# Two-layer transformer with three attention branches and grouped routed experts

A Trainium2 kernel in raw Bass, and a series of changes to it. Each change is traced through the code, then its result is given.

Five engine programs run a loop over `DEPTH` layers. The sync engine streams weight units into four `raw` slots; the scalar engine makes the high part `w_hi`, the vector engine the remainder `w_lo`, and the tensor engine multiplies such pairs into PSUM. The first part of a layer projects, rotates and attends in three branches, with one `rope_tmp` buffer shared by nine rotations. The second part routes tokens and runs four expert groups per pass from `before` to `end`; both counts are read from `rounds` by `value_load`, and each group step q adds its result to `xt`. All order between engines, and much of it within the vector engine, comes from counting semaphores, most of whose thresholds grow with `layer` or q.

## The inputs

The reference program's inputs, by name, type and shape:

~~~text
x: float32 [1, 256, 1024]
positions: int32 [1, 256]
g_mix: float32 [2, 1024]
w_in: float32 [2, 1024, 6560]
g_q_lat: float32 [2, 256]
w_uq: float32 [2, 256, 384]
g_kv_lat: float32 [2, 128]
w_ukv: float32 [2, 128, 512]
w_branch: float32 [2, 3, 256, 1024]
w_out: float32 [2, 1024, 1024]
g_ffn: float32 [2, 1024]
w_group_router: float32 [2, 1024, 4]
b_group_router: float32 [2, 4]
w_expert_router: float32 [2, 1024, 16]
b_expert_router: float32 [2, 16]
w_gate: float32 [2, 16, 1024, 256]
w_up: float32 [2, 16, 1024, 256]
w_down: float32 [2, 16, 256, 1024]
g_final: float32 [1024]
~~~

## The kernel

This version passes the check below. Parts that the changes do not touch are left out, as marked.

~~~python
import numpy as np
D_MODEL = 1024
SEQ = 256
DEPTH = 2
HEAD = 64
THETA = 10000.0
EPS = 1e-6
NEG = -1e30
P = 128
TILES = SEQ // P
CHUNKS = D_MODEL // P
BRANCHES = 3
WIDTH = D_MODEL // 4
HEADS = WIDTH // HEAD
NOPE, ROPE = 64, 32
MLA_QK = NOPE + ROPE
GROUPS, PER_GROUP = 4, 4
EXPERTS = GROUPS * PER_GROUP
DIL = ((128, 1), (512, 4), (2048, 16))
UNIT = CHUNKS * WIDTH
RAW_SLOTS = 4
SPLIT_SLOTS = 3
MIX = ["sbq", "sbk", "sbv", "cq", "ckv", "kr", "d0q", "d0k", "d0v", "uq", "ukv",
       "d1q", "d1k", "d1v", "d2q", "d2k", "d2v"]
MIX += [f"gate{i}" for i in range(12)] + [f"branch{n}" for n in range(3)] + [f"out{i}" for i in range(4)]
FILL = {"ckv": CHUNKS * 128, "kr": CHUNKS * MLA_QK, "uq": 2 * HEADS * MLA_QK, "ukv": 512}
MIX_UNITS = len(MIX)
MOE = ["A0", "B0", "A1", "B1", "D0", "A2", "B2", "D1", "A3", "B3", "D2", "D3"]
GROUP_UNITS = len(MOE)
MOE_UNITS = GROUPS * GROUP_UNITS
assert MIX_UNITS % RAW_SLOTS == MIX_UNITS % SPLIT_SLOTS == 0
assert GROUP_UNITS % RAW_SLOTS == GROUP_UNITS % SPLIT_SLOTS == 0
PJ = [(f"norm{c}", "dve") for c in range(4)]
# ... lines 34 to 42 left out
PJ_INDEX = {name: i for i, (name, _) in enumerate(PJ)}
PJ_BANKS = 3
PJ_TOTAL = {who: sum(w == who for _, w in PJ) for who in ("act", "dve")}
LAST_FILL = [{"uq": "uq1", "ukv": "ukvv"}.get(name, f"{name}_3" if name[:6] == "branch" else name)
             for name in MIX[:-4]]
ROTATIONS = ["sw_kr", "sw_d0q", "sw_d0k", "sw_mq0", "sw_mq1", "sw_d1q", "sw_d1k", "sw_d2q", "sw_d2k"]
JOBS = [("mla", h, None) for h in range(HEADS)] + [("dil", h, b) for h in range(HEADS) for b in range(2)]
CONST = {}
# ... lines 51 to 57 left out
CONST_COLS = _at
PARAM = {"g_mix": (0, 8), "g_ffn": (8, 16), "g_q": (16, 18), "g_kv": (18, 19), "router": (19, 179),
         "bias": (179, 199)}
PARAM_COLS = 199
DVE_LAYER_STEPS = 74
DVE_GROUP_STEPS = 4
ACT_LAYER_STEPS = 2
def build(nc, x, positions, mix_weights, moe_weights, params, g_final, constants, out):
# ... lines 66 to 69 left out
    ALU, ACT, AX = mybir.AluOpType, mybir.ActivationFunctionType, mybir.AxisListType
    cursor = [(nc.sbuf_base + 63) // 64 * 64]
    def place(name, shape, dtype=F32, at=None):
        size = 4 * int(np.prod(shape[1:]))
        if at is None:
            at = cursor[0]
            cursor[0] += (size + 31) // 32 * 32
        return nc.alloc_sbuf_tensor_at(name, shape, dtype, offset=at), at
# ... lines 78 to 143 left out
    slot_of, _ = place("slot_of", [P, TILES * GROUPS])
    gl, _ = place("gl", [P, TILES, GROUPS])
    el, _ = place("el", [P, TILES, EXPERTS])
    r1, _ = place("r1", [P, TILES, EXPERTS])
    r2, _ = place("r2", [P, TILES, EXPERTS])
    hot1, _ = place("hot1", [P, TILES, EXPERTS])
    hot2, _ = place("hot2", [P, TILES, EXPERTS])
    ghot, _ = place("ghot", [P, TILES, GROUPS])
    g1, _ = place("g1", [P, TILES, GROUPS])
    assert max(end_mix, cursor[0]) <= nc.sbuf_usable_end, (end_mix, cursor[0], nc.sbuf_usable_end)
    def const(name, rows=P):
        a, b = CONST[name]
        return cst[0:rows, a:b]
    def param(name):
        a, b = PARAM[name]
        return par[:, a:b]
    ctx = ExitStack()
    with ctx:
        ps = ctx.enter_context(nc.psum_tensor("ps", [P, 8, 512], F32))
        def sem(name):
            return ctx.enter_context(nc.semaphore(name))
        OV = ps[:, 3, :]
        SC = ps[:, 4:6, :].rearrange("p b n -> p (b n)")
        TR = ps[:, 6:8, :].rearrange("p b n -> p (b n)")
        GU = [ps[:, 0, :], ps[:, 1, :]]
        GU2 = ps[:, 0:2, :].rearrange("p b n -> p (b n)")
        HT = [ps[:, 2, 0:256], ps[:, 3, 0:256]]
        TR2 = ps[:, 6:8, 0:256]
        def alone(eng, sem_, value):
            eng.wait_ge(sem_, value)
            eng.sem_inc(waits_carried, 1)
        def two(ap):
            return ap.rearrange("p (b n) -> p b n", b=2)
        def pj(name):
            return ps[:, PJ_INDEX[name] % PJ_BANKS, :]
        weights_landed = [sem(f"weights_landed{s}") for s in range(RAW_SLOTS)]
        x_landed, const_landed, params_landed = sem("x_landed"), sem("const_landed"), sem("params_landed")
        pos_landed, gfin_landed, out_stored = sem("pos_landed"), sem("gfin_landed"), sem("out_stored")
        split_hi, split_lo = sem("split_hi"), sem("split_lo")
        out_used, a_used, d_used = sem("out_used"), sem("a_used"), sem("d_used")
# ... lines 184 to 188 left out
        params_ready = sem("params_ready")
        squares_ready, rstd_ready, hn_ready, pool_chain = (sem("squares_ready"), sem("rstd_ready"),
                                                           sem("hn_ready"), sem("pool_chain"))
        hT_hi_ready, hT_ready = sem("hT_hi_ready"), sem("hT_ready")
# ... lines 193 to 197 left out
        lat_normed, lat_hi_ready, lat_ready = sem("lat_normed"), sem("lat_hi_ready"), sem("lat_ready")
        roped = sem("roped")
        sc_full, max_ready, exp_ready, probs_ready = (sem("sc_full"), sem("max_ready"),
                                                      sem("exp_ready"), sem("probs_ready"))
# ... lines 202 to 205 left out
        mix_full, x_mixed = sem("mix_full"), sem("x_mixed")
        route_max, route_exp, ghot_ready, routed = (sem("route_max"), sem("route_exp"),
                                                    sem("ghot_ready"), sem("routed"))
        sel_ready, gather_full, selT_ready, xgf_ready = (sem("sel_ready"), sem("gather_full"),
                                                         sem("selT_ready"), sem("xgf_ready"))
        xg_hi_ready, xg_ready = sem("xg_hi_ready"), sem("xg_ready")
        gu_full, th_ready, hid_ready, ht_full = sem("gu_full"), sem("th_ready"), sem("hid_ready"), sem("ht_full")
        hidT_hi_ready, hidT_ready = sem("hidT_hi_ready"), sem("hidT_ready")
        y_full, y_hi_ready, y_ready, scatter_full, x_moe = (sem("y_full"), sem("y_hi_ready"), sem("y_ready"),
                                                            sem("scatter_full"), sem("x_moe"))
        out_ready, waits_carried = sem("out_ready"), sem("waits_carried")
        block = ctx.enter_context(nc.Block())
        def slot_width(n):
            return FILL.get(MIX[n], UNIT) if n < MIX_UNITS else UNIT
        def pj_emptied(name):
            i = PJ_INDEX[name]
            who = PJ[i][1]
            return who, sum(w == who for _, w in PJ[:i + 1])
        def spans(h, b, kind):
            if kind == "mla":
                return [(0, 0, 128, None), (1, 128, 256, None)]
            w = 128 * (b + 1)
            return [(b, g * w, w, g) for g in range(3)]
        @block.sync
        def _(sp):
            def load(n, slot, src, width):
                sp.wait_ge(split_lo, n + 1)
                sp.dma_start(raw[:, slot, 0:width], src).then_inc(weights_landed[slot], 16)
            sp.sem_inc(split_lo, RAW_SLOTS)
            with sp.Fori(0, DEPTH) as layer:
                alone(sp, routed, layer + 1)
                before = sp.value_load(rounds[0:1, 0:1], min_val=0, max_val=2 * DEPTH)
                first = sp.snap(layer * MIX_UNITS + before * MOE_UNITS)
                for u in range(MIX_UNITS):
                    load(first + u, u % RAW_SLOTS, mix_weights[layer, u, :, 0:slot_width(u)], slot_width(u))
                first = sp.snap((layer + 1) * MIX_UNITS + before * MOE_UNITS)
                for u in range(GROUP_UNITS):
                    load(first + u, u % RAW_SLOTS, moe_weights[layer, 0, u], UNIT)
                with sp.Fori(1, GROUPS) as g:
                    base = sp.snap(first + g * GROUP_UNITS)
                    for u in range(GROUP_UNITS):
                        load(base + u, u % RAW_SLOTS, moe_weights[layer, g, u], UNIT)
                alone(sp, routed, layer + 2)
                end = sp.value_load(rounds[0:1, 0:1], min_val=0, max_val=2 * DEPTH)
                with sp.If(end - before - 1):
                    with sp.Fori(0, GROUPS) as g:
                        base = sp.snap(first + MOE_UNITS + g * GROUP_UNITS)
                        for u in range(GROUP_UNITS):
                            load(base + u, u % RAW_SLOTS, moe_weights[layer, g, u], UNIT)
            end = sp.value_load(rounds[0:1, 0:1], min_val=0, max_val=2 * DEPTH)
            last = sp.snap(DEPTH * MIX_UNITS + end * MOE_UNITS)
            for u in range(SPLIT_SLOTS):
                load(last + u, u, mix_weights[0, u, :, 0:16], 16)
            sp.wait_ge(out_ready, 1)
            sp.dma_start(out.rearrange("(t p) d -> p t d", p=P), hn[:, :, :]).then_inc(out_stored, 16)
            sp.wait_ge(out_stored, 16)
            for s in range(RAW_SLOTS):
                sp.wait_ge(weights_landed[s], 16)
        @block.scalar
        def _(act):
            def split(u, width=UNIT):
                slot, out_slot = u % RAW_SLOTS, u % SPLIT_SLOTS
                act.wait_ge(weights_landed[slot], 16 * (landed + u // RAW_SLOTS + 1))
                act.activation(w_hi[:, out_slot, 0:width], raw[:, slot, 0:width], ACT.Copy).then_inc(split_hi, 1)
            act.dma_start(xt[:, :, :], x.rearrange("(t p) d -> p t d", p=P)).then_inc(x_landed, 16)
            act.dma_start(cst[:, :], constants).then_inc(const_landed, 16)
            act.dma_start(pos_i[:, :], positions.broadcast_to([P, SEQ])).then_inc(pos_landed, 16)
            act.dma_start(all_params[:, :, :], params.rearrange("l p n -> p l n")).then_inc(params_landed, 16)
# ... lines 274 to 276 left out
                act.activation(rope[name][:, :], turns[:, :], ACT.Sin).then_inc(sin_done, 1)
            landed = 0
            for u in range(SPLIT_SLOTS):
                split(u)
            def squares():
                for t in range(TILES):
                    act.activation(hn[:, t, :], xt[:, t, :], ACT.Square,
                                   accum_out=stat[:, t:t + 1]).then_inc(squares_ready, 1)
            act.wait_ge(x_landed, 16)
            with act.Fori(0, DEPTH) as layer:
                alone(act, routed, layer + 1)
                before = act.value_load(rounds[0:1, 0:1], min_val=0, max_val=2 * DEPTH)
                landed = act.snap(layer * (MIX_UNITS // RAW_SLOTS) + before * (MOE_UNITS // RAW_SLOTS))
                def full(name):
                    act.wait_ge(pj_full, layer * len(PJ) + PJ_INDEX[name] + 1)
                def after(u):
                    if u < MIX_UNITS - 4:
                        full(LAST_FILL[u])
                    elif u < MIX_UNITS - 1:
                        act.wait_ge(out_used, layer * 3 + u - (MIX_UNITS - 4) + 1)
                    else:
                        act.wait_ge(mix_full, layer + 1)
                    split(u + SPLIT_SLOTS, slot_width(u + SPLIT_SLOTS))
                def copy(name, dst, src=None):
                    full(name)
                    act.activation(dst, pj(name) if src is None else src, ACT.Copy).then_inc(pj_act, 1)
                act.wait_ge(x_moe, before * GROUPS)
                squares()
                for c in range(4):
                    act.wait_ge(pj_dve, layer * PJ_TOTAL["dve"] + c + 1)
                    act.activation(hT_hi[:, 2 * c:2 * c + 2, :], hTf[:, 2 * c:2 * c + 2, :],
                                   ACT.Copy).then_inc(hT_hi_ready, 1)
                after(0)
                copy("sbq", sbq[:, :, :])
                after(1)
                copy("sbk", sbk[:, :, :])
# ... lines 313 to 354 left out
                def exps(j):
                    kind, h, b = JOBS[j]
                    act.wait_ge(max_ready, layer * len(JOBS) + j + 1)
                    rows = ((0, 128), (128, 384)) if kind == "mla" else ((0, 384 * (b + 1)),)
                    for i, (lo, hi) in enumerate(rows):
                        ins = act.activation(probs[:, j % 2, lo:hi], probs[:, j % 2, lo:hi], ACT.Exp,
                                             bias=stat[:, 8 + 4 * (j % 2) + i:9 + 4 * (j % 2) + i],
                                             accum_out=stat[:, 16 + 4 * (j % 2) + i:17 + 4 * (j % 2) + i])
                    ins.then_inc(exp_ready, 1)
                def out_of_transposes(j):
                    kind, h, b = JOBS[j]
                    n = 6 if b == 1 else 3
                    act.wait_ge(tr_full, layer * len(JOBS) + j + 1)
                    if j == HEADS:
                        act.wait_ge(ov_full, layer * BRANCHES + 2)
                    elif j >= 1:
                        act.wait_ge(av_done, layer * (len(JOBS) - 2) + j - (j > HEADS))
                    act.activation(pT[:, 0:n, :], TR[:, 0:128 * n], ACT.Copy).then_inc(pT_ready, 1)
                for i in range(12):
# ... lines 374 to 393 left out
                    act.activation(m_hi[:, 2 * j:2 * j + 2, :], merged[:, 2 * j:2 * j + 2, :], ACT.Copy,
                                   scale=0.5).then_inc(m_hi_ready, 1)
                for u in range(32, 36):
                    after(u)
                act.wait_ge(x_mixed, layer + 1)
                squares()
                act.wait_ge(route_max, layer + 1)
                ins = act.activation(g1[:, :, :], g1[:, :, :], ACT.Exp)
                act.activation(stat[:, 36:38], stat[:, 36:38], ACT.Exp).then_inc(route_exp, 1)
                alone(act, routed, layer + 2)
                end = act.value_load(rounds[0:1, 0:1], min_val=0, max_val=2 * DEPTH)
                with act.Fori(before, end) as r:
                    with act.Fori(0, GROUPS) as g:
                        q = act.snap(r * GROUPS + g)
                        landed = act.snap((layer + 1) * (MIX_UNITS // RAW_SLOTS) + q * (GROUP_UNITS // RAW_SLOTS))
                        act.wait_ge(gather_full, q + 1)
                        act.activation(selT[:, :, :], SC[:, 0:256], ACT.Copy).then_inc(selT_ready, 1)
                        act.wait_ge(xgf_ready, q + 1)
                        act.activation(xg_hi[:, :, :], xgf[:, :, :], ACT.Copy).then_inc(xg_hi_ready, 1)
                        def tanh(e):
                            act.wait_ge(gu_full, q * PER_GROUP + e + 1)
                            act.activation(th[:, e % 2, :], GU[e % 2][:, 0:WIDTH], ACT.Tanh,
                                           scale=0.5).then_inc(th_ready, 1)
                        def hidT(e):
                            act.wait_ge(ht_full, q * PER_GROUP + e + 1)
                            act.activation(hidT_hi[:, e % 2, :, :], HT[e % 2], ACT.Copy).then_inc(hidT_hi_ready, 1)
# ... lines 420 to 427 left out
                            elif name[0] == "B":
                                act.wait_ge(gu_full, q * PER_GROUP + e + 1)
                            elif e < 3:
                                act.wait_ge(d_used, q * 3 + e + 1)
                            else:
                                act.wait_ge(y_full, q + 1)
                            split(u + SPLIT_SLOTS)
                        act.wait_ge(y_full, q + 1)
                        act.activation(y_hi[:, :], SC[:, :], ACT.Copy).then_inc(y_hi_ready, 1)
            act.wait_ge(x_moe, end * GROUPS)
            squares()
        @block.gpsimd
        def _(pool):
            def rsqrt(out_, in_, exponent):
                return pool.tensor_tensor(out_, in_, exponent, ALU.pow)
            def norm_rstd(n):
                alone(pool, squares_ready, TILES * (n + 1))
                pool.tensor_scalar(stat[:, 2:4], stat[:, 0:2], 1.0 / D_MODEL, EPS, ALU.mult,
                                   ALU.add).then_inc(pool_chain, 1)
                pool.wait_ge(pool_chain, n + 1)
                rsqrt(stat[:, 4:6], stat[:, 2:4], const("minus_half")).then_inc(rstd_ready, 1)
            pool.wait_ge(const_landed, 16)
            with pool.Fori(0, DEPTH) as layer:
                norm_rstd(layer * 2)
                pool.wait_ge(lat_var, layer + 1)
                half = const("minus_half")[:, 0:1].broadcast_to([P, SEQ])
                rsqrt(lat_rs[:, 0, :], lat_rs[:, 0, :], half)
                rsqrt(lat_rs[:, 1, :], lat_rs[:, 1, :], half).then_inc(lat_rstd, 1)
                norm_rstd(layer * 2 + 1)
            norm_rstd(2 * DEPTH)
        @block.vector
        def _(dve):
            steps = {"layer": 0, "group": 0, "pass": 0}
            def link(ins, base):
                steps["layer"] += 1
                ins.then_inc(dve_chain, 1)
                dve.wait_ge(dve_chain, base + steps["layer"])
            def glink(ins):
                steps["group"] += 1
                ins.then_inc(dve_gchain, 1)
                dve.wait_ge(dve_gchain, q * DVE_GROUP_STEPS + steps["group"])
            setup = [0]
            def slink(ins):
                setup[0] += 1
                ins.then_inc(setup_chain, 1)
                dve.wait_ge(setup_chain, setup[0])
            def split(n, u, width=UNIT):
                dve.wait_ge(split_hi, n + 1)
                slot = u % SPLIT_SLOTS
                dve.tensor_tensor(w_lo[:, slot, 0:width], raw[:, u % RAW_SLOTS, 0:width],
                                  w_hi[:, slot, 0:width].bitcast(F32), ALU.subtract).then_inc(split_lo, 1)
            slink(dve.memset(rounds_f[:, :], 0.0))
            dve.tensor_copy(rounds[:, :], rounds_f[:, :]).then_inc(routed, 1)
            dve.wait_ge(pos_landed, 16)
            dve.wait_ge(const_landed, 16)
            slink(dve.tensor_copy(pos_f[:, :], pos_i[:, :]))
            two_pi = 2 * np.pi
# ... lines 485 to 502 left out
            dve.wait_ge(params_landed, 16)
            dve.wait_ge(sin_done, 4)
            def normed(n):
                dve.wait_ge(rstd_ready, n + 1)
                for t in range(TILES):
                    ins = dve.tensor_scalar(hn[:, t, :], xt[:, t, :], stat[:, 4 + t:5 + t], None, ALU.mult)
                return ins
            with dve.Fori(0, DEPTH) as layer:
                steps["layer"] = 0
                alone(dve, routed, layer + 1)
                before = dve.value_load(rounds[0:1, 0:1], min_val=0, max_val=2 * DEPTH)
                first = dve.snap(layer * MIX_UNITS + before * MOE_UNITS)
                base = dve.snap(layer * DVE_LAYER_STEPS)
                def chain(ins):
                    link(ins, base)
                def full(name):
                    dve.wait_ge(pj_full, layer * len(PJ) + PJ_INDEX[name] + 1)
                def after(u):
                    split(first + u + SPLIT_SLOTS, u + SPLIT_SLOTS, slot_width(u + SPLIT_SLOTS))
                def scaled_transposes(prefix, gain, c):
                    full(f"{prefix}{c}")
                    g = param(gain)[:, 2 * c:2 * c + 2].unsqueeze(2).broadcast_to([P, 2, SEQ])
                    dve.tensor_tensor(hTf[:, 2 * c:2 * c + 2, :],
                                      pj(f"{prefix}{c}").rearrange("p (c t) -> p c t", c=2), g,
                                      ALU.mult).then_inc(pj_dve, 1)
                def rotate(name, dst, rows, width, cos, sin):
                    full(name)
                    dve.wait_ge(roped, layer * 9 + ROTATIONS.index(name))
                    swapped = pj(name)[rows, 0:width].rearrange("p (h t) -> p h t", t=SEQ)
                    h = width // SEQ
                    table = lambda k: rope[k][rows, :].unsqueeze(1).broadcast_to([dst.shape[0], h, SEQ])
                    dve.tensor_tensor(rope_tmp[rows, 0:h, :], swapped, table(sin), ALU.mult).then_inc(pj_dve, 1)
                    chain(dve.tensor_tensor(dst, dst, table(cos), ALU.mult))
                    return dve.tensor_tensor(dst, dst, rope_tmp[rows, 0:h, :], ALU.add)
                chain(dve.tensor_copy(par[:, :], all_params[:, layer, :]))
                normed(layer * 2).then_inc(hn_ready, 1)
                def low_hT(c):
                    dve.wait_ge(hT_hi_ready, layer * 4 + c + 1)
                    dve.tensor_tensor(hT_lo[:, 2 * c:2 * c + 2, :], hTf[:, 2 * c:2 * c + 2, :],
                                      hT_hi[:, 2 * c:2 * c + 2, :].bitcast(F32), ALU.subtract).then_inc(hT_ready, 1)
# ... lines 543 to 561 left out
                def strict(buf, lo, hi, w):
                    view = buf[:, lo:hi].rearrange("p (h t) -> p h t", t=w)
                    mask = const("sb_mask")[:, 0:w].unsqueeze(1).broadcast_to([P, HEADS, w])
                    return dve.tensor_tensor(view, view, mask, ALU.mult)
# ... lines 566 to 577 left out
                dve.tensor_copy(mk[NOPE:MLA_QK, :, :],
                                kr[NOPE:MLA_QK, :].unsqueeze(1).broadcast_to([ROPE, HEADS, SEQ])).then_inc(roped, 1)
                dve.wait_ge(lat_rstd, layer + 1)
                for c in range(3):
# ... lines 582 to 594 left out
                rows = slice(0, P)
                rotate("sw_d0q", dq[0][:, :, :], rows, 512, "cos64", "sin64").then_inc(roped, 1)
                dve.wait_ge(wexp_ready, layer + 1)
                for z, lo, hi, w in blocks:
                    ins = strict(sb_b, lo, hi, w)
                ins.then_inc(w_ready, 1)
                rotate("sw_d0k", dk[0][:, :, :], rows, 512, "cos64", "sin64").then_inc(roped, 1)
                after(9)
                def low_o(n):
                    dve.wait_ge(o_hi_ready, layer * BRANCHES + n + 1)
                    dve.tensor_tensor(o_lo[n][:, :, :], OV.rearrange("p (c t) -> p c t", c=2),
                                      o_hi[n][:, :, :].bitcast(F32), ALU.subtract).then_inc(o_ready, 1)
# ... lines 607 to 609 left out
                for i in range(2):
                    rotate(f"sw_mq{i}", mq[rows, 2 * i:2 * i + 2, :], rows, 512, "cos96", "sin96").then_inc(roped, 1)
                rows = slice(0, P)
                after(11)
                after(12)
                after(13)
                rotate("sw_d1q", dq[1][:, :, :], rows, 512, "cos64", "sin64").then_inc(roped, 1)
                after(14)
                rotate("sw_d1k", dk[1][:, :, :], rows, 512, "cos64", "sin64").then_inc(roped, 1)
                after(15)
                after(16)
                rotate("sw_d2q", dq[2][:, :, :], rows, 512, "cos64", "sin64").then_inc(roped, 1)
                def masked(j):
                    kind, h, b = JOBS[j]
                    dve.wait_ge(sc_full, layer * len(JOBS) + j + 1)
                    w = 768 if b == 1 else 384
                    mask = const("mla_mask" if kind == "mla" else f"dil_mask{b}")
# ... lines 627 to 634 left out
                def normalised(j):
                    kind, h, b = JOBS[j]
                    dve.wait_ge(exp_ready, layer * len(JOBS) + j + 1)
                    w = 768 if b == 1 else 384
                    rows = ((0, 128), (128, 384)) if kind == "mla" else ((0, w),)
                    s, r = 16 + 4 * (j % 2), 24 + 4 * (j % 2)
                    chain(dve.reciprocal(stat[:, r:r + len(rows)], stat[:, s:s + len(rows)]))
                    for i, (lo, hi) in enumerate(rows):
                        ins = dve.tensor_scalar(probs[:, j % 2, lo:hi], probs[:, j % 2, lo:hi],
                                                stat[:, r + i:r + i + 1], None, ALU.mult)
                    ins.then_inc(probs_ready, 1)
                for i in range(12):
# ... lines 647 to 651 left out
                    if i == 0:
                        rotate("sw_d2k", dk[2][:, :, :], rows, 512, "cos64", "sin64").then_inc(roped, 1)
                    masked(i)
                normalised(11)
# ... lines 656 to 696 left out
                def over(col, n):
                    return stat[:, col:col + 2].unsqueeze(2).broadcast_to([P, TILES, n])
                def first_largest(hot, values, top, tmp, n):
                    chain(dve.tensor_reduce(stat[:, top:top + 2], values, AX.X, ALU.max))
                    chain(dve.tensor_tensor(tmp, values, over(top, n), ALU.is_equal))
                    order = const(f"first{n}").unsqueeze(1).broadcast_to([P, TILES, n])
                    chain(dve.tensor_tensor(tmp, tmp, order, ALU.mult))
                    chain(dve.tensor_reduce(stat[:, 34:36], tmp, AX.X, ALU.max))
                    return dve.tensor_tensor(hot, tmp, over(34, n), ALU.is_equal)
                first_largest(ghot[:, :, :], gl[:, :, :], 32, g1[:, :, :], GROUPS).then_inc(ghot_ready, 1)
                dve.wait_ge(ghot_ready, layer + 1)
                chain(dve.tensor_tensor(g1[:, :, :], gl[:, :, :], over(32, GROUPS), ALU.subtract))
# ... lines 709 to 720 left out
                full("rank")
                rank = pj("rank")[:, 0:TILES * GROUPS]
                chain(dve.scalar_tensor_tensor(out=slot_of[:, :], in0=rank, scalar=1.0, in1=gh8,
                                               op0=ALU.add, op1=ALU.mult))
# ... lines 725 to 730 left out
                chain(dve.tensor_tensor(rounds_f[:, :], rounds_f[:, :], stat[0:1, 45:46], ALU.add))
                dve.tensor_copy(rounds[:, :], rounds_f[:, :]).then_inc(routed, 1)
                dve.wait_ge(route_exp, layer + 1)
                chain(dve.tensor_reduce(stat[:, 46:48], g1[:, :, :], AX.X, ALU.add))
                chain(dve.tensor_scalar(stat[:, 48:50], stat[:, 36:38], 1.0, 2.0, ALU.add, ALU.mult))
                chain(dve.tensor_tensor(stat[:, 50:52], stat[:, 48:50], stat[:, 46:48], ALU.mult))
                chain(dve.reciprocal(stat[:, 52:54], stat[:, 50:52]))
                chain(dve.tensor_tensor(stat[:, 54:56], stat[:, 52:54], stat[:, 36:38], ALU.mult))
                chain(dve.tensor_tensor(hot1[:, :, :], hot1[:, :, :], over(52, EXPERTS), ALU.mult))
                chain(dve.tensor_tensor(hot2[:, :, :], hot2[:, :, :], over(54, EXPERTS), ALU.mult))
                chain(dve.tensor_tensor(comb[:, :, :], hot1[:, :, :], hot2[:, :, :], ALU.add))
                assert steps["layer"] == DVE_LAYER_STEPS, steps
                alone(dve, routed, layer + 2)
                end = dve.value_load(rounds[0:1, 0:1], min_val=0, max_val=2 * DEPTH)
                with dve.Fori(before, end) as r:
                    with dve.Fori(0, GROUPS) as g:
                        steps["group"] = 0
                        q = dve.snap(r * GROUPS + g)
                        first = dve.snap((layer + 1) * MIX_UNITS + q * GROUP_UNITS)
                        for t in range(TILES):
                            dve.tensor_scalar(sel[:, t, :], const("iota"), slot_of[:, bass.ds(g + t * GROUPS, 1)],
                                              None, ALU.is_equal)
                        dve.tensor_copy(gcomb[:, :, :], comb[:, :, bass.ds(g * PER_GROUP, PER_GROUP)]).then_inc(sel_ready, 1)
# ... lines 754 to 761 left out
                        def hidden(e):
                            dve.wait_ge(th_ready, q * PER_GROUP + e + 1)
                            glink(dve.scalar_tensor_tensor(out=hid[:, e % 2, :], in0=th[:, e % 2, :], scalar=1.0,
                                                           in1=GU[e % 2][:, 0:WIDTH], op0=ALU.add, op1=ALU.mult))
                            dve.scalar_tensor_tensor(out=hid[:, e % 2, :], in0=hid[:, e % 2, :],
                                                     scalar=scomb[:, e:e + 1], in1=GU[e % 2][:, WIDTH:2 * WIDTH],
                                                     op0=ALU.mult, op1=ALU.mult).then_inc(hid_ready, 1)
                        def low_hidT(e):
                            dve.wait_ge(hidT_hi_ready, q * PER_GROUP + e + 1)
                            dve.tensor_tensor(hidT_lo[:, e % 2, :, :], HT[e % 2].rearrange("p (c s) -> p c s", s=P),
                                              hidT_hi[:, e % 2, :, :].bitcast(F32), ALU.subtract).then_inc(hidT_ready, 1)
# ... lines 773 to 781 left out
                        dve.tensor_tensor(xt[:, 0, :], xt[:, 0, :], TR, ALU.add)
                        dve.tensor_tensor(xt[:, 1, :], xt[:, 1, :], GU2, ALU.add).then_inc(x_moe, 1)
                        assert steps["group"] == DVE_GROUP_STEPS, steps
                    dve.tensor_scalar(slot_of[:, :], slot_of[:, :], -float(P), None, ALU.add).then_inc(dve_pchain, 1)
# ... lines 786 to 788 left out
            for t in range(TILES):
                ins = dve.scalar_tensor_tensor(out=hn[:, t, :], in0=xt[:, t, :], scalar=stat[:, 4 + t:5 + t],
                                               in1=gfin[:, :], op0=ALU.mult, op1=ALU.mult)
            ins.then_inc(out_ready, 1)
        @block.tensor
        def _(pe):
            def product(out_, lhs, rhs, start, stop, **kw):
                pe.matmul(out_, lhs[1], rhs[0], start=start, stop=False, **kw)
                pe.matmul(out_, lhs[0], rhs[1], start=False, stop=False, **kw)
                return pe.matmul(out_, lhs[0], rhs[0], start=False, stop=stop, **kw)
            def weights(u, width, cols):
                slot = u % SPLIT_SLOTS
                return tuple(w[:, slot, 0:width].rearrange("p (k n) -> p k n", n=cols) for w in (w_hi, w_lo))
            def at(pair, *index):
                return tuple(w[(slice(None), *index)] for w in pair)
            def use(n):
                pe.wait_ge(split_lo, RAW_SLOTS + n + 1)
            pe.wait_ge(const_landed, 16)
            hT, o, m = (hT_hi, hT_lo), list(zip(o_hi, o_lo)), (m_hi, m_lo)
            with pe.Fori(0, DEPTH) as layer:
                alone(pe, routed, layer + 1)
                before = pe.value_load(rounds[0:1, 0:1], min_val=0, max_val=2 * DEPTH)
                first = pe.snap(layer * MIX_UNITS + before * MOE_UNITS)
                def bank(name):
                    i = PJ_INDEX[name]
                    if i >= PJ_BANKS:
                        who, count = pj_emptied(PJ[i - PJ_BANKS][0])
                        pe.wait_ge({"act": pj_act, "dve": pj_dve}[who], layer * PJ_TOTAL[who] + count)
                    return pj(name)
                def transposes(prefix):
                    for c2 in range(4):
                        b = bank(f"{prefix}{c2}")
                        for c in range(2):
                            for t in range(TILES):
                                ins = pe.transpose(b[:, c * SEQ + t * P:c * SEQ + (t + 1) * P],
                                                   hn[:, t, (2 * c2 + c) * P:(2 * c2 + c + 1) * P], const("ident"))
                        ins.then_inc(pj_full, 1)
# ... lines 826 to 837 left out
                def features(name, wait=None):
                    project(MIX.index(name), [(name, [(0, P, 0), (P, P, SEQ)])], WIDTH, wait=wait)
                def tokens(name):
                    u = MIX.index(name)
                    w = weights(u, UNIT, WIDTH)
                    use(first + u)
                    b = bank(name)
                    for t in range(TILES):
                        for k in range(CHUNKS):
                            ins = product(b[:, t * WIDTH:(t + 1) * WIDTH], at(hT, k, slice(t * P, (t + 1) * P)),
                                          at(w, k), k == 0, k == CHUNKS - 1)
                    ins.then_inc(pj_full, 1)
                def act_has(name):
                    pe.wait_ge(pj_act, layer * PJ_TOTAL["act"] + pj_emptied(name)[1])
                def swap(name, src, rows, perm):
                    act_has(name)
                    b = bank(f"sw_{SWAPS[name]}")
                    pe.matmul(b[0:rows, 0:int(np.prod(src.shape[1:]))], const(perm, rows)[:, 0:rows], src,
                              start=True, stop=True).then_inc(pj_full, 1)
                SWAPS = {"kr": "kr", "d0q": "d0q", "d0k": "d0k", "uq0": "mq0", "uq1": "mq1",
                         "d1q": "d1q", "d1k": "d1k", "d2q": "d2q", "d2k": "d2k"}
                def place_of(h):
                    return 2 * (h % 2) + h // 2
                def half(h):
                    return slice(HEAD * (h % 2), HEAD * (h % 2) + HEAD)
# ... lines 863 to 940 left out
                swap("d1k", dk[1][:, :, :], P, "swap64")
                features("d2k")
                tokens("d2v")
                swap("d2q", dq[2][:, :, :], P, "swap64")
                def scores(j):
                    kind, h, b = JOBS[j]
                    if j >= 1:
                        pe.wait_ge(max_ready, layer * len(JOBS) + j)
                    if kind == "mla":
                        pe.wait_ge(roped, layer * 9 + 5)
                        act_has("ukvv")
                    else:
                        pe.wait_ge(roped, layer * 9 + 9)
                    for b_, lo, n, g in spans(h, b, kind):
                        qs = slice(b_ * P, (b_ + 1) * P)
                        if kind == "mla":
                            q_, k_ = mq[0:MLA_QK, h, qs], mk[0:MLA_QK, h, 0:n]
                        else:
                            q_, k_ = dq[g][half(h), h // 2, qs], dk[g][half(h), h // 2, 0:n]
                        ins = pe.matmul(SC[:, lo:lo + n], q_, k_, start=True, stop=True)
                    ins.then_inc(sc_full, 1)
                def transposed(j):
                    pe.wait_ge(probs_ready, layer * len(JOBS) + j + 1)
                    if j >= 1:
                        pe.wait_ge(pT_ready, layer * len(JOBS) + j)
                    for i in range(6 if JOBS[j][2] == 1 else 3):
                        ins = pe.transpose(TR[:, i * P:(i + 1) * P], probs[:, j % 2, i * P:(i + 1) * P], const("ident"))
                    ins.then_inc(tr_full, 1)
                def values(j):
                    kind, h, b = JOBS[j]
                    pe.wait_ge(pT_ready, layer * len(JOBS) + j + 1)
                    if j in (0, HEADS):
                        pe.wait_ge(o_ready, layer * BRANCHES + (1 if j == 0 else 2))
# ... lines 974 to 996 left out
                def branch(n):
                    u = MIX.index(f"branch{n}")
                    pe.wait_ge(o_ready, layer * BRANCHES + n + 1)
                    project(u, [(f"branch{n}_{j}", [((2 * j + f) * P, P, f * SEQ) for f in range(2)])
                                for j in range(4)], D_MODEL, act_in=o[n], chunks=2)
# ... lines 1002 to 1007 left out
                for i in range(4):
                    u = MIX.index(f"out{i}")
                    w = weights(u, UNIT, D_MODEL)
                    use(first + u)
# ... lines 1012 to 1026 left out
                                        start=k == 0, stop=k == CHUNKS - 1)
                ins.then_inc(pj_full, 1)
                pe.wait_ge(ghot_ready, layer + 1)
                b = bank("rank")
                pe.matmul(b[:, 0:4], const("before"), ghot[:, 0, :], start=True, stop=True)
                pe.matmul(b[:, 4:8], const("ones"), ghot[:, 0, :], start=True, stop=False)
                pe.matmul(b[:, 4:8], const("before"), ghot[:, 1, :], start=False, stop=True)
                pe.matmul(b[:, 8:12], const("ones"), ghot[:, 0, :], start=True, stop=False)
                pe.matmul(b[:, 8:12], const("ones"), ghot[:, 1, :], start=False, stop=True).then_inc(pj_full, 1)
                alone(pe, routed, layer + 2)
                end = pe.value_load(rounds[0:1, 0:1], min_val=0, max_val=2 * DEPTH)
                with pe.Fori(before, end) as r:
                    with pe.Fori(0, GROUPS) as g:
                        q = pe.snap(r * GROUPS + g)
                        first = pe.snap((layer + 1) * MIX_UNITS + q * GROUP_UNITS)
                        pe.wait_ge(sel_ready, q + 1)
                        pe.wait_ge(x_moe, q)
                        for t in range(TILES):
                            pe.transpose(SC[:, t * P:(t + 1) * P], sel[:, t, :], const("ident"))
                        for t in range(TILES):
                            pe.matmul(SC[:, 512:512 + PER_GROUP], sel[:, t, :], gcomb[:, t, :], start=t == 0, stop=t == 1)
                        for c in range(CHUNKS):
                            for t in range(TILES):
                                ins = pe.matmul(TR[:, c * P:(c + 1) * P], hn[:, t, c * P:(c + 1) * P], sel[:, t, :],
                                                start=t == 0, stop=t == 1)
                        ins.then_inc(gather_full, 1)
                        xg = (xg_hi, xg_lo)
                        def gate_up(e):
                            if e == 0:
                                pe.wait_ge(xg_ready, q + 1)
                            for i, part in enumerate("AB"):
                                u = MOE.index(f"{part}{e}")
                                w = weights(u, UNIT, 2 * WIDTH)
                                use(first + u)
                                for k in range(4):
                                    ins = product(GU[e % 2], at(xg, 4 * i + k), at(w, k),
                                                  (i, k) == (0, 0), (i, k) == (1, 3))
                                ins.then_inc(a_used if i == 0 else gu_full, 1)
# ... lines 1065 to 1134 left out
def rows_of_chunks(w):
    n = w.shape[-1]
    return w.reshape(-1, P, n).transpose(1, 0, 2).reshape(P, -1)
def unit_of(parts):
    out = np.zeros((P, UNIT), np.float32)
    out[:, :parts.shape[1]] = parts
    return out
# ... lines 1142 to 1199 left out
def kernel(**inputs):
# ... lines 1201 to 1210 left out
    args = [nc.dram_tensor(name, a.shape, mybir.dt.from_np(a.dtype), kind="ExternalInput").ap()
            for name, a in arrays.items()]
    out = nc.dram_tensor("out", (SEQ, D_MODEL), mybir.dt.float32, kind="ExternalOutput").ap()
# ... lines 1214 to 1217 left out
~~~

## The check

Each version is built for the chip and then run in the instruction-level simulator with its race detector on. The run must end, and the outputs must be finite and agree with the reference within bounds. A version can fail by a data race (a PSUM bank conflict among them), a semaphore race, a deadlock, NaN or inf, wrong values, a read of memory that it has not written, or a refusal by the build. The simulator fills memory that was never written with NaN and refuses most reads of bytes that still belong to an earlier tile.

## Change 1, to the kernel above

~~~diff
--- before.py
+++ after.py
@@ -283,6 +283,7 @@
                     act.activation(hn[:, t, :], xt[:, t, :], ACT.Square,
                                    accum_out=stat[:, t:t + 1]).then_inc(squares_ready, 1)
             act.wait_ge(x_landed, 16)
+            act.sem_inc(x_moe, 1)
             with act.Fori(0, DEPTH) as layer:
                 alone(act, routed, layer + 1)
                 before = act.value_load(rounds[0:1, 0:1], min_val=0, max_val=2 * DEPTH)
@@ -300,7 +301,7 @@
                 def copy(name, dst, src=None):
                     full(name)
                     act.activation(dst, pj(name) if src is None else src, ACT.Copy).then_inc(pj_act, 1)
-                act.wait_ge(x_moe, before * GROUPS)
+                act.wait_ge(x_moe, before * GROUPS + 1)
                 squares()
                 for c in range(4):
                     act.wait_ge(pj_dve, layer * PJ_TOTAL["dve"] + c + 1)
@@ -434,7 +435,7 @@
                             split(u + SPLIT_SLOTS)
                         act.wait_ge(y_full, q + 1)
                         act.activation(y_hi[:, :], SC[:, :], ACT.Copy).then_inc(y_hi_ready, 1)
-            act.wait_ge(x_moe, end * GROUPS)
+            act.wait_ge(x_moe, end * GROUPS + 1)
             squares()
         @block.gpsimd
         def _(pool):
@@ -947,10 +948,10 @@
                     if j >= 1:
                         pe.wait_ge(max_ready, layer * len(JOBS) + j)
                     if kind == "mla":
-                        pe.wait_ge(roped, layer * 9 + 5)
+                        pe.wait_ge(roped, layer * len(ROTATIONS) + 5)
                         act_has("ukvv")
                     else:
-                        pe.wait_ge(roped, layer * 9 + 9)
+                        pe.wait_ge(roped, layer * len(ROTATIONS) + 9)
                     for b_, lo, n, g in spans(h, b, kind):
                         qs = slice(b_ * P, (b_ + 1) * P)
                         if kind == "mla":
@@ -1040,7 +1041,7 @@
                         q = pe.snap(r * GROUPS + g)
                         first = pe.snap((layer + 1) * MIX_UNITS + q * GROUP_UNITS)
                         pe.wait_ge(sel_ready, q + 1)
-                        pe.wait_ge(x_moe, q)
+                        pe.wait_ge(x_moe, q + 1)
                         for t in range(TILES):
                             pe.transpose(SC[:, t * P:(t + 1) * P], sel[:, t, :], const("ident"))
                         for t in range(TILES):
~~~

The scalar engine adds one to `x_moe` before its layer loop, the printed waits on `x_moe` each rise by one, and two `roped` thresholds use `len(ROTATIONS)` in place of 9. Two things are to be checked: whether every wait on `x_moe` asks for the same count of finished `xt` updates as before, and whether the rewritten `roped` thresholds in `scores` equal the nine increments per layer.

The vector engine raises `x_moe` once per group step, on `dve.tensor_tensor(xt[:, 1, :], xt[:, 1, :], GU2, ALU.add).then_inc(x_moe, 1)`. `act.sem_inc(x_moe, 1)` stands before the layer loop and runs once, so the count is the finished additions plus at most one. A wait for `q + 1` therefore opens only with q additions finished, and waits for `before * GROUPS + 1` and `end * GROUPS + 1` only with `before * 4` and `end * 4`. The added one depends on `x_landed`, a load that needs no group step, and precedes the scalar engine's own first wait, where `before` is 0 and the threshold 1. No wait is weaker and none stalls.

`ROTATIONS` holds nine names, so `len(ROTATIONS)` is 9. The increments of `roped` in a layer are the `mk` copy for `sw_kr`, then `sw_d0q`, `sw_d0k`, `sw_mq0`, `sw_mq1`, `sw_d1q`, `sw_d1k`, `sw_d2q` and `sw_d2k`: nine. The offset 5 still covers both `mq` rotations, the offset 9 all of them.

Verdict: it passes the check.

Result: the version passed the check.

## Change 2, on top of change 1

~~~diff
--- before.py
+++ after.py
@@ -528,7 +528,8 @@
                                       ALU.mult).then_inc(pj_dve, 1)
                 def rotate(name, dst, rows, width, cos, sin):
                     full(name)
-                    dve.wait_ge(roped, layer * 9 + ROTATIONS.index(name))
+                    if name != ROTATIONS[0]:
+                        dve.wait_ge(roped, layer * len(ROTATIONS) + ROTATIONS.index(name))
                     swapped = pj(name)[rows, 0:width].rearrange("p (h t) -> p h t", t=SEQ)
                     h = width // SEQ
                     table = lambda k: rope[k][rows, :].unsqueeze(1).broadcast_to([dst.shape[0], h, SEQ])
@@ -948,10 +949,10 @@
                     if j >= 1:
                         pe.wait_ge(max_ready, layer * len(JOBS) + j)
                     if kind == "mla":
-                        pe.wait_ge(roped, layer * len(ROTATIONS) + 5)
+                        pe.wait_ge(roped, layer * 9 + 5)
                         act_has("ukvv")
                     else:
-                        pe.wait_ge(roped, layer * len(ROTATIONS) + 9)
+                        pe.wait_ge(roped, layer * 9 + 9)
                     for b_, lo, n, g in spans(h, b, kind):
                         qs = slice(b_ * P, (b_ + 1) * P)
                         if kind == "mla":
~~~

In `rotate` the wait on `roped` is skipped for the first rotation and otherwise counts with `len(ROTATIONS)`, while `scores` goes back to the literal 9. Two things are to be checked: whether the `sw_kr` write to `rope_tmp` is ordered after the previous layer's last read of it without that wait, and whether all `roped` thresholds still match the increments made per layer.

The last read of `rope_tmp` in a layer is the closing addition of `sw_d2k`, which raises `roped` to `layer * 9 + 9`. In `scores` each of the eight `dil` jobs waits for that count before its matmuls, and each job's last matmul raises `sc_full`. `JOBS` has twelve entries, and `masked(11)` makes the vector engine wait for `layer * 12 + 12` of them. That call stands before the next layer's `sw_kr` rotation in the vector program. The chain runs from the read to `roped`, to the tensor engine, to `sc_full`, and only then to the `sw_kr` write, so the order holds without the skipped wait. In layer 0 the skipped threshold was 0.

`ROTATIONS` has nine names, and a layer raises `roped` nine times: the `mk` copy for `sw_kr`, two for `d0`, two for `mq`, two for `d1`, two for `d2`. Rotation k from 1 to 8 waits for `layer * 9 + k`, the rotations before it. In `scores` the literal 9 gives offsets 5 and 9, which these nine increments reach.

Verdict: it passes the check.

Result: the version passed the check.

## Change 3, to the kernel above

~~~diff
--- before.py
+++ after.py
@@ -169,9 +169,6 @@
         GU2 = ps[:, 0:2, :].rearrange("p b n -> p (b n)")
         HT = [ps[:, 2, 0:256], ps[:, 3, 0:256]]
         TR2 = ps[:, 6:8, 0:256]
-        def alone(eng, sem_, value):
-            eng.wait_ge(sem_, value)
-            eng.sem_inc(waits_carried, 1)
         def two(ap):
             return ap.rearrange("p (b n) -> p b n", b=2)
         def pj(name):
@@ -213,7 +210,7 @@
         hidT_hi_ready, hidT_ready = sem("hidT_hi_ready"), sem("hidT_ready")
         y_full, y_hi_ready, y_ready, scatter_full, x_moe = (sem("y_full"), sem("y_hi_ready"), sem("y_ready"),
                                                             sem("scatter_full"), sem("x_moe"))
-        out_ready, waits_carried = sem("out_ready"), sem("waits_carried")
+        out_ready = sem("out_ready")
         block = ctx.enter_context(nc.Block())
         def slot_width(n):
             return FILL.get(MIX[n], UNIT) if n < MIX_UNITS else UNIT
@@ -233,7 +230,8 @@
                 sp.dma_start(raw[:, slot, 0:width], src).then_inc(weights_landed[slot], 16)
             sp.sem_inc(split_lo, RAW_SLOTS)
             with sp.Fori(0, DEPTH) as layer:
-                alone(sp, routed, layer + 1)
+                sp.wait_ge(routed, layer + 1)
+                sp.wait_ge(routed, 1)
                 before = sp.value_load(rounds[0:1, 0:1], min_val=0, max_val=2 * DEPTH)
                 first = sp.snap(layer * MIX_UNITS + before * MOE_UNITS)
                 for u in range(MIX_UNITS):
@@ -245,7 +243,8 @@
                     base = sp.snap(first + g * GROUP_UNITS)
                     for u in range(GROUP_UNITS):
                         load(base + u, u % RAW_SLOTS, moe_weights[layer, g, u], UNIT)
-                alone(sp, routed, layer + 2)
+                sp.wait_ge(routed, layer + 2)
+                sp.wait_ge(routed, 1)
                 end = sp.value_load(rounds[0:1, 0:1], min_val=0, max_val=2 * DEPTH)
                 with sp.If(end - before - 1):
                     with sp.Fori(0, GROUPS) as g:
@@ -284,7 +283,8 @@
                                    accum_out=stat[:, t:t + 1]).then_inc(squares_ready, 1)
             act.wait_ge(x_landed, 16)
             with act.Fori(0, DEPTH) as layer:
-                alone(act, routed, layer + 1)
+                act.wait_ge(routed, layer + 1)
+                act.wait_ge(routed, 1)
                 before = act.value_load(rounds[0:1, 0:1], min_val=0, max_val=2 * DEPTH)
                 landed = act.snap(layer * (MIX_UNITS // RAW_SLOTS) + before * (MOE_UNITS // RAW_SLOTS))
                 def full(name):
@@ -400,7 +400,8 @@
                 act.wait_ge(route_max, layer + 1)
                 ins = act.activation(g1[:, :, :], g1[:, :, :], ACT.Exp)
                 act.activation(stat[:, 36:38], stat[:, 36:38], ACT.Exp).then_inc(route_exp, 1)
-                alone(act, routed, layer + 2)
+                act.wait_ge(routed, layer + 2)
+                act.wait_ge(routed, 1)
                 end = act.value_load(rounds[0:1, 0:1], min_val=0, max_val=2 * DEPTH)
                 with act.Fori(before, end) as r:
                     with act.Fori(0, GROUPS) as g:
@@ -441,7 +442,8 @@
             def rsqrt(out_, in_, exponent):
                 return pool.tensor_tensor(out_, in_, exponent, ALU.pow)
             def norm_rstd(n):
-                alone(pool, squares_ready, TILES * (n + 1))
+                pool.wait_ge(squares_ready, TILES * (n + 1))
+                pool.wait_ge(const_landed, 16)
                 pool.tensor_scalar(stat[:, 2:4], stat[:, 0:2], 1.0 / D_MODEL, EPS, ALU.mult,
                                    ALU.add).then_inc(pool_chain, 1)
                 pool.wait_ge(pool_chain, n + 1)
@@ -509,7 +511,8 @@
                 return ins
             with dve.Fori(0, DEPTH) as layer:
                 steps["layer"] = 0
-                alone(dve, routed, layer + 1)
+                dve.wait_ge(routed, layer + 1)
+                dve.wait_ge(routed, 1)
                 before = dve.value_load(rounds[0:1, 0:1], min_val=0, max_val=2 * DEPTH)
                 first = dve.snap(layer * MIX_UNITS + before * MOE_UNITS)
                 base = dve.snap(layer * DVE_LAYER_STEPS)
@@ -740,7 +743,8 @@
                 chain(dve.tensor_tensor(hot2[:, :, :], hot2[:, :, :], over(54, EXPERTS), ALU.mult))
                 chain(dve.tensor_tensor(comb[:, :, :], hot1[:, :, :], hot2[:, :, :], ALU.add))
                 assert steps["layer"] == DVE_LAYER_STEPS, steps
-                alone(dve, routed, layer + 2)
+                dve.wait_ge(routed, layer + 2)
+                dve.wait_ge(routed, 1)
                 end = dve.value_load(rounds[0:1, 0:1], min_val=0, max_val=2 * DEPTH)
                 with dve.Fori(before, end) as r:
                     with dve.Fori(0, GROUPS) as g:
@@ -806,7 +810,8 @@
             pe.wait_ge(const_landed, 16)
             hT, o, m = (hT_hi, hT_lo), list(zip(o_hi, o_lo)), (m_hi, m_lo)
             with pe.Fori(0, DEPTH) as layer:
-                alone(pe, routed, layer + 1)
+                pe.wait_ge(routed, layer + 1)
+                pe.wait_ge(routed, 1)
                 before = pe.value_load(rounds[0:1, 0:1], min_val=0, max_val=2 * DEPTH)
                 first = pe.snap(layer * MIX_UNITS + before * MOE_UNITS)
                 def bank(name):
@@ -1033,7 +1038,8 @@
                 pe.matmul(b[:, 4:8], const("before"), ghot[:, 1, :], start=False, stop=True)
                 pe.matmul(b[:, 8:12], const("ones"), ghot[:, 0, :], start=True, stop=False)
                 pe.matmul(b[:, 8:12], const("ones"), ghot[:, 1, :], start=False, stop=True).then_inc(pj_full, 1)
-                alone(pe, routed, layer + 2)
+                pe.wait_ge(routed, layer + 2)
+                pe.wait_ge(routed, 1)
                 end = pe.value_load(rounds[0:1, 0:1], min_val=0, max_val=2 * DEPTH)
                 with pe.Fori(before, end) as r:
                     with pe.Fori(0, GROUPS) as g:
~~~

The helper `alone` and its semaphore `waits_carried` go, and each call becomes the original wait followed by a second wait on `routed` or `const_landed`. Two things are to be checked: whether each loop-dependent wait on `routed` is accepted by the build and holds the `value_load` of `rounds` after it, and whether both waits in `norm_rstd` hold before `tensor_scalar` reads `stat`.

`routed` rises once in the setup, on `dve.tensor_copy(rounds[:, :], rounds_f[:, :]).then_inc(routed, 1)`, and once per layer on the same copy. A wait for `layer + 1` therefore stands for the previous layer's copy (in layer 0 the setup's) and one for `layer + 2` for this layer's. The threshold is a register value, as in `sp.wait_ge(split_lo, n + 1)`, and two waits in a row already stand in `pe.wait_ge(sel_ready, q + 1)` and `pe.wait_ge(x_moe, q)`, so the form is one the build takes. The second wait asks for 1, which the first has already secured. Both precede `value_load` in the same program, so `rounds` is read after its copy.

In `norm_rstd` the first wait asks for `TILES * (n + 1)`, that is 2 to 10 as n runs from 0 to 4. Each `squares` call raises `squares_ready` twice, on the very activations that write `stat` through `accum_out`. The pool engine has passed `const_landed` at 16 before its loop, and the count does not fall. Both waits stand before `tensor_scalar`, so it reads finished sums and cannot stall on the second.

Verdict: it passes the check.

Result: the version passed the check.

## Change 4, on top of change 1

~~~diff
--- before.py
+++ after.py
@@ -435,7 +435,7 @@
                             split(u + SPLIT_SLOTS)
                         act.wait_ge(y_full, q + 1)
                         act.activation(y_hi[:, :], SC[:, :], ACT.Copy).then_inc(y_hi_ready, 1)
-            act.wait_ge(x_moe, end * GROUPS + 1)
+            act.wait_ge(x_moe, end * GROUPS)
             squares()
         @block.gpsimd
         def _(pool):
@@ -528,7 +528,8 @@
                                       ALU.mult).then_inc(pj_dve, 1)
                 def rotate(name, dst, rows, width, cos, sin):
                     full(name)
-                    dve.wait_ge(roped, layer * 9 + ROTATIONS.index(name))
+                    if name != ROTATIONS[0]:
+                        dve.wait_ge(roped, layer * len(ROTATIONS) + ROTATIONS.index(name))
                     swapped = pj(name)[rows, 0:width].rearrange("p (h t) -> p h t", t=SEQ)
                     h = width // SEQ
                     table = lambda k: rope[k][rows, :].unsqueeze(1).broadcast_to([dst.shape[0], h, SEQ])
~~~

The scalar engine's last wait on `x_moe` loses its added one, and `rotate` skips its `roped` wait for the first rotation and otherwise uses `len(ROTATIONS)`. Two things are to be checked: whether the last `squares` reads `xt` only after the final group's additions, and whether `sw_kr` writes `rope_tmp` only after the previous layer's last rotation has read it.

In the version it starts from, `act.sem_inc(x_moe, 1)` runs once before the layer loop, so `x_moe` equals the finished additions to `xt` plus one. The group steps run up to q = `end * GROUPS - 1`, which makes `end * GROUPS` additions. The last wait now asks for `end * GROUPS` and opens with one fewer. With one pass per layer `end` is 2: the wait for 8 is met by seven additions and the extra one.

The scalar engine leaves the loop after its `y_hi` copy, which waited for `y_full`, and `squares` then reads `xt[:, 0, :]`. The addition of step 7, `dve.tensor_tensor(xt[:, 0, :], xt[:, 0, :], TR, ALU.add)`, writes those bytes and is not covered by the count, so read and write race.

The `rotate` edit is sound. `sw_d2k` raises `roped` to `layer * 9 + 9`, the eight `dil` jobs in `scores` wait for it, and `masked(11)` waits for all twelve `sc_full` increments before the next layer's `sw_kr` writes `rope_tmp`. `len(ROTATIONS)` is 9.

Verdict: it fails with a data race.

Result: the version failed with a data race.

~~~text
RaceCondition: Single-core race (core 0)
WRITE(xt_52) without proper synchronization with prior op READ(xt_52) which is Activation instruction #439, but this WRITE is only synchronized with Activation instructions through #438.
Prior Instruction I-1481 : ACT Activation wait:S[x_moe]>=R[Activation_tmp_1478] out=[dt.float32@hn_53_set:[[2048, 128], [1, 1024]], dt.float32@stat_75_set:[[64, 128], [1, 1]]] in=[dt.float32@xt_52_set:[[2048, 128], [1, 1024]], 0, 1, 0] func=ActivationFunctionType.Square  update:S[squares_ready]++1
Current Instruction I-2582 : DVE TensorTensor wait:S[scatter_full]>=R[DVE_tmp_2484] out=[dt.float32@xt_52_set:[[2048, 128], [1, 1024]]] in=[dt.float32@xt_52_set:[[2048, 128], [1, 1024]], dt.float32@ps_set+3072:[[4096, 128], [1, 1024]]] op=AluOpType.add 
~~~

## Change 5, on top of change 3

~~~diff
--- before.py
+++ after.py
@@ -401,7 +401,6 @@
                 ins = act.activation(g1[:, :, :], g1[:, :, :], ACT.Exp)
                 act.activation(stat[:, 36:38], stat[:, 36:38], ACT.Exp).then_inc(route_exp, 1)
                 act.wait_ge(routed, layer + 2)
-                act.wait_ge(routed, 1)
                 end = act.value_load(rounds[0:1, 0:1], min_val=0, max_val=2 * DEPTH)
                 with act.Fori(before, end) as r:
                     with act.Fori(0, GROUPS) as g:
@@ -443,7 +442,6 @@
                 return pool.tensor_tensor(out_, in_, exponent, ALU.pow)
             def norm_rstd(n):
                 pool.wait_ge(squares_ready, TILES * (n + 1))
-                pool.wait_ge(const_landed, 16)
                 pool.tensor_scalar(stat[:, 2:4], stat[:, 0:2], 1.0 / D_MODEL, EPS, ALU.mult,
                                    ALU.add).then_inc(pool_chain, 1)
                 pool.wait_ge(pool_chain, n + 1)
@@ -512,7 +510,6 @@
             with dve.Fori(0, DEPTH) as layer:
                 steps["layer"] = 0
                 dve.wait_ge(routed, layer + 1)
-                dve.wait_ge(routed, 1)
                 before = dve.value_load(rounds[0:1, 0:1], min_val=0, max_val=2 * DEPTH)
                 first = dve.snap(layer * MIX_UNITS + before * MOE_UNITS)
                 base = dve.snap(layer * DVE_LAYER_STEPS)
@@ -530,7 +527,6 @@
                                       ALU.mult).then_inc(pj_dve, 1)
                 def rotate(name, dst, rows, width, cos, sin):
                     full(name)
-                    dve.wait_ge(roped, layer * 9 + ROTATIONS.index(name))
                     swapped = pj(name)[rows, 0:width].rearrange("p (h t) -> p h t", t=SEQ)
                     h = width // SEQ
                     table = lambda k: rope[k][rows, :].unsqueeze(1).broadcast_to([dst.shape[0], h, SEQ])
~~~

The second wait goes after one `routed` wait on the scalar engine, one on the vector engine and the `squares_ready` wait in `norm_rstd`, and `rotate` loses its wait on `roped`. Two things are to be checked: whether the instruction after each remaining loop-dependent wait can be built with that wait directly before it, and whether each rotation writes `rope_tmp` only after the previous one has read it.

On the scalar and vector engines the wait that remains asks for `layer + 2` or `layer + 1` of `routed`, at least the 1 that was dropped, and `value_load` follows it. In `norm_rstd` the `squares_ready` wait now stands directly before `tensor_scalar`, the form of `dve.wait_ge(rstd_ready, n + 1)` before `dve.tensor_scalar`; `const_landed` was awaited before the loop. These places keep their order.

Each rotation writes `rope_tmp` with a product that raises `pj_dve`, waits through `chain` for the cosine product, then reads `rope_tmp` in an addition that, in every rotation but `sw_kr`, raises `roped`. After `sw_d0q`, the waits before the `sw_d0k` write are on `wexp_ready` and, in `full`, on `pj_full`. The last `chain` count belongs to the cosine product, one instruction before the reading addition. The dropped `roped` wait, for `layer * 9 + 2`, was the one that counted that addition, so the `sw_d0k` write is unordered with it. The strict FIFO queue starts the read first, but the race detector requires a semaphore.

Verdict: it fails with a data race.

Result: the version failed with a data race.

~~~text
RaceCondition: Single-core race (core 0)
WRITE(rope_tmp_104) without proper synchronization with prior op READ(rope_tmp_104) which is DVE instruction #84, but this WRITE is only synchronized with DVE instructions through #83.
Prior Instruction I-1769 : DVE TensorTensor wait:S[dve_chain]>=R[DVE_tmp_1766] out=[dt.float32@d0q_84_set:[[512, 128], [1, 512]]] in=[dt.float32@d0q_84_set:[[512, 128], [1, 512]], dt.float32@rope_tmp_104_set:[[512, 128], [1, 512]]] op=AluOpType.add  update:S[roped]++1
Current Instruction I-1776 : DVE TensorTensor wait:S[pj_full]>=R[DVE_tmp_1773] out=[dt.float32@rope_tmp_104_set:[[512, 128], [1, 512]]] in=[dt.float32@ps_set:[[4096, 128], [1, 512]], dt.float32@rope_sin64_72_set:[[256, 128], [0, 2], [1, 256]]] op=AluOpType.mult  update:S[pj_dve]++1
~~~
